# A change to a kernel

A Trainium2 kernel in raw Bass. Each change is traced through the code before it is run; then its result is given, and at the end why.

## The inputs

From the reference program:

~~~python
D_MODEL = 1024
BATCH = 1
SEQ = 1024
DEPTH = 2
HEAD_DIM = 64
A_HEADS = D_MODEL // 4 // HEAD_DIM
A_WIDTH = A_HEADS * HEAD_DIM
B_HEADS = D_MODEL // 2 // (2 * HEAD_DIM)
B_QK = B_HEADS * 2 * HEAD_DIM
B_V = B_HEADS * 2 * HEAD_DIM
C_WIDTH = D_MODEL // 4
MIX_WIDTH = A_WIDTH + B_V + C_WIDTH
IN_COLS = 3 * A_WIDTH + 2 * B_QK + B_V + 3 * C_WIDTH
SPLITS = (A_WIDTH, 2 * A_WIDTH, 3 * A_WIDTH,
          3 * A_WIDTH + B_QK, 3 * A_WIDTH + 2 * B_QK, 3 * A_WIDTH + 2 * B_QK + B_V,
          3 * A_WIDTH + 2 * B_QK + B_V + C_WIDTH, 3 * A_WIDTH + 2 * B_QK + B_V + 2 * C_WIDTH)
DILATED_PATTERNS = ((128, 1), (512, 4), (2048, 16))
Q_BLOCK = 128
CONV_WIDTH = 3
D_FF = ((8 * D_MODEL // 3 + 127) // 128) * 128
ROPE_THETA = 500000.0
ROPE_FRACTION = 4
NORM_EPS = 1e-6
SUBLN_EPS = 1e-5
kernel_name = "hybrid_dilated_diffattn_shortconv_block"
_drawn_inputs = setup_inputs
def setup_inputs(seed: int = 0) -> dict:
    key = jax.random.key(seed)
    ks = jax.random.split(key, 16)
    def nrm(k, shape, scale):
        return jax.random.normal(k, shape, jnp.float32) * scale
    return {
        "x": nrm(ks[0], (BATCH, SEQ, D_MODEL), 1.0),
        "positions": jnp.tile(jnp.arange(SEQ, dtype=jnp.int32)[None, :], (BATCH, 1)),
        "norm_mix_g": 1.0 + nrm(ks[1], (DEPTH, D_MODEL), 0.05),
        "w_in": nrm(ks[2], (DEPTH, D_MODEL, IN_COLS), D_MODEL ** -0.5),
        "lambda_q1": nrm(ks[3], (DEPTH, HEAD_DIM), 0.1),
        "lambda_k1": nrm(ks[4], (DEPTH, HEAD_DIM), 0.1),
        "lambda_q2": nrm(ks[5], (DEPTH, HEAD_DIM), 0.1),
        "lambda_k2": nrm(ks[6], (DEPTH, HEAD_DIM), 0.1),
        "subln_g": 1.0 + nrm(ks[7], (DEPTH, 2 * HEAD_DIM), 0.05),
        "conv_mix_w": nrm(ks[8], (DEPTH, CONV_WIDTH, C_WIDTH), CONV_WIDTH ** -0.5),
        "w_out": nrm(ks[9], (DEPTH, MIX_WIDTH, D_MODEL), MIX_WIDTH ** -0.5),
        "norm_ffn_g": 1.0 + nrm(ks[10], (DEPTH, D_MODEL), 0.05),
        "w_up": nrm(ks[11], (DEPTH, D_MODEL, 2 * D_FF), D_MODEL ** -0.5),
        "conv_ffn_w": nrm(ks[12], (DEPTH, CONV_WIDTH, D_FF), CONV_WIDTH ** -0.5),
        "w_down": nrm(ks[13], (DEPTH, D_FF, D_MODEL), D_FF ** -0.5),
        "final_g": 1.0 + nrm(ks[14], (D_MODEL,), 0.05),
    }
def setup_inputs(seed=0):
    import zlib
    import numpy as np
    out = dict(_drawn_inputs(seed))
    spreads = {}
    factors = {}
    for name, (base, spread) in spreads.items():
        noise = np.random.default_rng([zlib.crc32(name.encode()), seed]).standard_normal(out[name].shape)
        drawn = base * np.exp(spread * noise) if base else spread * noise
        out[name] = __import__('jax').numpy.asarray(drawn.astype(out[name].dtype))
    for name, factor in factors.items():
        out[name] = (out[name] * factor).astype(out[name].dtype)
    return out
~~~

## The kernel

This version passes the check below. Parts that the changes do not touch are left out, as marked.

~~~python
import math
from contextlib import ExitStack
import numpy as np
import concourse.bass as bass
import concourse.mybir as mybir
P = 128
D_MODEL = 1024
SEQ = 1024
DEPTH = 2
HEAD_DIM = 64
A_UNITS = D_MODEL // 4 // P
B_UNITS = D_MODEL // 2 // P
C_UNITS = D_MODEL // 4 // P
D_FF = ((8 * D_MODEL // 3 + 127) // 128) * 128
F_TILES = D_FF // P
KT = D_MODEL // P
QB = SEQ // P
HALF = 512
# ... lines 19 to 25 left out
NORM_EPS, SUBLN_EPS = 1e-6, 1e-5
# ... lines 27 to 40 left out
SUMMED_FFN, SUMMED = 5, 7
# ... lines 42 to 50 left out
SUMS = ("S1", "S3", "S2", "S4")
# ... lines 52 to 103 left out
FINAL = ATTENDING - 1
EARLY, OPENED = (0, 1, 2), (3, 4)
LATE = (5, 6, 7)
LATE_ORDER = ((5, 0), (6, 0), (7, 0), (7, 1), (6, 1), (5, 1))
NARROW = "narrow"
OUT_TILES = EARLY + OPENED + (NARROW,) + LATE + (LATE[0],)
OUT_ORDER = OPENED + EARLY + LATE
# ... lines 111 to 134 left out
    for layer in range(DEPTH):
# ... lines 136 to 151 left out
    blocks, products, downs = [], 0, 0
# ... lines 153 to 171 left out
    blocks = []
# ... lines 173 to 188 left out
def build(nc, x_t, positions, stream, vectors, first_g, rope, identity, causal, dilation, out_t):
# ... lines 190 to 193 left out
    summed = nc.dram_tensor("summed", (DEPTH, len(SUMS), F_TILES, P, HALF), f32, kind="Internal").ap()
# ... lines 195 to 198 left out
    with ctx:
        def sbuf(name, shape, dtype=f32):
            return ctx.enter_context(nc.sbuf_tensor(name, shape, dtype))
        def sem(name):
            return ctx.enter_context(nc.semaphore(name))
# ... lines 204 to 217 left out
        (x_hi, x_lo, prob, k_lo, v_cur, v_next, heads, rstd_all, cos_t, sin_t, dilated_mask, causal_mask) = shared(
            ("x_hi", [P, KT, SEQ], f32r), ("x_lo", [P, KT, SEQ], f32r), ("prob", [P, 2, 2, SEQ], f32),
            ("k_lo", [P, 2, SEQ], f32r), ("v_cur", [P, QB, P], f32), ("v_next", [P, SEQ], f32),
            ("heads", [P, QB, P], f32), ("rstd_all", [P, SEQ], f32), ("cos_t", [P, SEQ], f32),
            ("sin_t", [P, SEQ], f32), ("dilated_mask", [P, SEQ], f32), ("causal_mask", [P, SEQ], bf16))
        _, x_second = shared(("below_second", [P, 6, KT // 2, 2, HALF], f32), ("x_second", [P, 2, KT // 2, HALF], f32))
# ... lines 224 to 227 left out
        for name in ("B22", "T3", "T2", "T4", "B11", "B21", "T1"):
# ... lines 229 to 235 stand in the diff
        neg_top = sbuf("neg_top", [P, 2, 2])
        total_share = sbuf("total_share", [P, 2, 2, 2])
        total, share = total_share[:, 0, :, :], total_share[:, 1, :, :]
# ... lines 239 to 244 stand in the diff
            return tensor[:, n // 4, n % 4 // 2, n % 2 * HALF:(n % 2 + 1) * HALF]
# ... lines 246 to 259 left out
        lam, lam_exp = heads[:, 6, 0:2 * DEPTH], heads[:, 7, 0:2 * DEPTH]
        place, angle, turns = (heads[:, n, :] for n in range(2, 5))
        sine, cosine = heads[:, 0, :], heads[:, 1, :]
        squares = ((q_next[:, :], k_next[:, :], v_next[:, :], v_cur[:, :, :].rearrange("p b d -> p (b d)"),
                    padded[:, PAD:], prob[:, 0, 1, :], prob[:, 1, 0, :], prob[:, 1, 1, :]),
                   (q_next[:, :], k_next[:, :], heads[:, :, :].rearrange("p b d -> p (b d)"), rstd_all[:, :],
                    x_squares[:, :], more_x_squares[:, :], padded[:, PAD:]))
# ... lines 267 to 273 stand in the diff
        def bank(b, n=1):
            return ps[:, b:b + n, :].rearrange("p b t -> p (b t)")
        PROJ, SCORE, TURNED, HEAD = 0, 2, 6, 7
        CHAINED, SINGLE = (4, 5, 6, 7), (0, 1, 3, 2)
        UP_ADDED = (5, 6, 6, 7)
# ... lines 279 to 285 stand in the diff
        OPEN_BANKS = {OPENED[0]: (PROJ, PROJ + 1), OPENED[1]: (SCORE, SCORE + 2)}
        def groups(i, dilated):
            return [(j, b, min(4, i + 1 - b)) for b in range(0, i + 1, 4) for j in ((1, 0) if dilated else (0,))]
        def half_added(layer, m, t):
            return (layer + 1) * ADDS - (2 - t) * KT + m + 1
# ... lines 291 to 304 left out
        warm_ready = sem("warm_ready")
        pool_seq = sem("pool_seq")
        vectors_in, gain_in = sem("vectors_in"), sem("gain_in")
        eye_in, masks_in = sem("eye_in"), sem("masks_in")
# ... lines 309 to 312 left out
        lam_ready, lam_summed, lam_exped = sem("lam_ready"), sem("lam_summed"), sem("lam_exped")
        angle_ready, tables_free = sem("angle_ready"), sem("tables_free")
        dve_seq, act_seq = sem("dve_seq"), sem("act_seq")
        x_hi_ready, x_lo_ready = sem("x_hi_ready"), sem("x_lo_ready")
        half_done, evac_done = sem("half_done"), sem("evac_done")
        down_done, add_done = sem("down_done"), sem("add_done")
        block_raw, block_hi, block_ready = sem("block_raw"), sem("block_hi"), sem("block_ready")
        product_done, first_kept, combined = sem("product_done"), sem("first_kept"), sem("combined")
# ... lines 321 to 333 stand in the diff
        score_done, top_done = sem("score_done"), sem("top_done")
# ... lines 335 to 348 left out
        out_ready, out_done = sem("out_ready"), sem("out_done")
# ... lines 350 to 543 left out
        def _(pool):
# ... lines 545 to 681 left out
            def add_squares(rows, parts, m, other):
                combine(rows[m][:, parts], rows[m][:, parts], rows[other][:, parts], ALU.add)
            def sum_ffn(layer):
                rows = squares[1]
                for t in range(2):
                    pool.wait_ge(squares_ready[t], KT * (2 * layer + 1) + SUMMED_FFN)
                add_squares(rows, slice(0, SEQ), 0, 1)
                split()
                for m, other in ((2, 3), (0, 2), (0, 4)):
                    add_squares(rows, slice(0, SEQ), m, other)
                pool.sem_inc(pairs_ready, 1)
            def sum_last(t):
                for m in range(0, SUMMED - 1, 2):
                    pool.wait_ge(squares_ready[t], KT * 2 * DEPTH + m + 2)
# ... lines 696 to 707 stand in the diff
                        .then_inc(out_by_pool, 1)
# ... lines 709 to 717 left out
            def angles():
# ... lines 719 to 721 left out
                pool.tensor_scalar(angle, angle, turn_by[:, 0:1], None, ALU.mult).then_inc(pool_seq, 1)
# ... lines 723 to 806 left out
        def _(pe):
# ... lines 808 to 834 left out
            def project_half(n, t, b, between={}):
                s = ready(n)
                take_bank(b)
                for k in range(KT):
                    if k in between:
                        between[k]()
                    ended = three_pass(bank(b), s, slice(k * P, (k + 1) * P), x_hi[:, k, halves_of_t[t]],
                                       x_lo[:, k, halves_of_t[t]], k == 0, k == KT - 1)
                half_ends(b, ended)
            def out_rows(n, t, b, units, start, stop, between={}):
                s = slot_of(n)
                for u in units:
# ... lines 847 to 849 left out
                    ended = three_pass(bank(b), s, slice(u * P, (u + 1) * P), hi[:, halves_of_t[t]],
# ... lines 851 to 857 left out
            def rows_of_product(n, x, b, fresh=None, between={}, start=True, stop=True):
                hi, lo = x_blocks[x]
                for k in range(KT // 2):
# ... lines 861 to 868 left out
                    ended = block_pass(bank(b), n, k, hi[:, k, :], lo[:, k, :], start and k == 0,
                                       stop and k == KT // 2 - 1)
                return ended
# ... lines 872 to 874 left out
                rows_of_product(n, x, b, fresh).then_inc(product_done, 1)
# ... lines 876 to 882 stand in the diff
                        take_bank(b)
                    elif i == 5:
                        pe.wait_ge(first_out, 4 * layer + 1)
                    ended = rows_of_product(blocks[a], x, b, layer, between.get(i, {}), i in (0, 1, 4, 5), i in (2, 3, 6, 7))
                    if i:
                        ended.then_inc(product_done, 1)
# ... lines 889 to 965 left out
            def last_down(layer):
                blocks = [next_block() for _ in range(4)]
                def part(f, m, t, b):
                    return block_pass(bank(b), blocks[m // (KT // 2) * 2 + f], m % (KT // 2),
                                      mix_hi[f][:, halves_of_t[t]], mix_lo[f][:, halves_of_t[t]], f == 0, f == 1)
                pe.wait_ge(mix_ready, layer + 1)
                pe.wait_ge(add_done, half_added(layer, 0, 0) - 1)
                for f in range(2):
                    if f:
                        pe.wait_ge(last_lo, 2 * layer + 1)
                    for m, b in enumerate(ROW_BANKS):
                        if m % (KT // 2) == 0:
                            pe.wait_ge(block_ready, blocks[m // (KT // 2) * 2 + f] + 1)
                        if f == 0 and b in ADDED_UP:
                            pe.wait_ge(combined, PRODUCTS * ((layer + 1) * F_TILES - 1) + ADDED_UP[b])
                        ended = part(f, m, 0, b)
                        if f:
                            ended.then_inc(down_done, 1)
                last = layer == DEPTH - 1
                pe.wait_ge(last_lo, 2 * (layer + 1))
# ... lines 986 to 993 stand in the diff
                        b = ROW_BANKS[m]
                    if last and m >= len(RING):
                        pe.wait_ge(add_done, half_added(layer, m - len(RING), 1))
                    else:
                        pe.wait_ge(add_done, half_added(layer, ROW_BANKS.index(b), 0))
                    for f in range(2):
                        ended = part(f, m, 1, b)
# ... lines 1001 to 1054 stand in the diff
                def heads_of_x(i, t):
                    s, b = ready(tiles[i]), banks[i] + t
                    take_bank(b)
                    if fed is not None:
                        pe.wait_ge(add_done, half_added(fed, ROW_BANKS.index(b), 1))
                    for k in order:
                        w = slice(k * P, (k + 1) * P)
# ... lines 1062 to 1067 left out
                def rests_of_x(i, t):
                    for k in order:
# ... lines 1070 to 1072 left out
                        ended = pe.matmul(bank(banks[i] + t), w_hi[:, slot_of(tiles[i]), w], x_lo[:, k, halves_of_t[t]],
                                          start=False, stop=k == order[-1])
                    half_ends(banks[i] + t, ended)
# ... lines 1076 to 1080 left out
                if fed is not None:
# ... lines 1082 to 1103 stand in the diff
                    if g:
                        pe.wait_ge(top_done, 2 * (g - 1) + 2 - j)
                    for n in range(0, keys, HALF):
                        wide = min(HALF, keys - n)
                        out = ps[:, SCORE + 2 * j + n // HALF, 0:wide]
                        pe.matmul(out, q_split[:, j, queries], k_twice[:, j, n:n + wide], start=True, stop=False)
                        ended = pe.matmul(out, q_split[:, j, queries], k_lo[:, j, n:n + wide], start=False, stop=True)
                    ended.then_inc(score_done, 1)
            def turn_group(g, i, dilated, layer, u, n):
                j, b0, blocks = groups(i, dilated)[n]
# ... lines 1114 to 1119 left out
                for b in range(blocks):
                    ended = pe.transpose(ps[:, TURNED, b * P:(b + 1) * P], prob[:, g % 2, j, (b0 + b) * P:(b0 + b + 1) * P],
# ... lines 1122 to 1124 left out
            def attend_group(g, i, dilated, layer, u, n):
                j, b0, blocks = groups(i, dilated)[n]
# ... lines 1127 to 1150 left out
            def attention(layer):
# ... lines 1152 to 1162 left out
                for u in range(ATTENDING):
                    dilated = u < A_UNITS
                    for i in range(QB):
# ... lines 1166 to 1240 left out
                        for m in range(len(todo)):
# ... lines 1242 to 1245 left out
                            else:
                                ended = attend_group(g, i, dilated, layer, u, m)
                        if left is None:
                            ended.then_inc(head_done, 1)
            def out_projection(layer):
# ... lines 1251 to 1269 left out
                for n, m in enumerate(EARLY):
                    for t in range(2):
                        b = banks[(2 * n + t) % 4]
# ... lines 1273 to 1280 stand in the diff
                late[LATE[0], 1] = next_tile()
                for i, (m, t) in enumerate(LATE_ORDER):
# ... lines 1283 to 1285 left out
                    half_ends(b, out_rows(late[m, t], t, b, tuple(range(MIX_UNITS)), True, True, between.get((m, t), {})))
            for layer in range(DEPTH):
# ... lines 1288 to 1305 left out
        def _(act):
            seen = Seen()
            turned, block_at = [0], [0]
            def load_table(function):
                act.activation(warm[:, 0:1], warm[:, 1:2], function).then_inc(act_seq, 1)
                act.wait_ge(act_seq, seen(act_seq))
            def head_tile(m, t, by):
                act.activation(x_hi[:, m, halves_of_t[t]], h[:, m, halves_of_t[t]], ACT.Copy, scale=by)\
# ... lines 1314 to 1322 stand in the diff
                        act.wait_ge(x_in[t][m // 2], 16)
                        head_tile(m, t, gain[:, m:m + 1])
                    for m in range(KT):
                        square_tile(squares[0][m][:, halves_of_t[t]], m, t)
            def keep_first_product(layer, f):
# ... lines 1328 to 1331 left out
                act.activation(out, bank(STEADY[0][2]), ACT.Copy).then_inc(first_kept, 1)
# ... lines 1333 to 1337 left out
            def prepare_ffn(layer):
# ... lines 1339 to 1348 left out
                def round_row(x, k):
# ... lines 1350 to 1354 left out
                    act.activation(x_blocks[x][0][:, k, :], raw(x, k), ACT.Copy).then_inc(b_hi_ready, 1)
# ... lines 1356 to 1368 stand in the diff
                round_row("B22", 1)
# ... lines 1370 to 1374 left out
                for x, k in ROUNDED[ROUNDED.index(("B12", 0)):ROUNDED.index(("T2", 0))]:
# ... lines 1376 to 1398 left out
            def prepare_next(layer):
                for t in range(2):
                    for m in range(KT):
                        act.wait_ge(add_done, half_added(layer, m, t))
                        head_tile(m, t, gain_of(layer, V_NEXT_G, m))
                    for m in range(KT):
# ... lines 1405 to 1421 stand in the diff
                act.activation(turned_groups[turned[0] % 2][:, 0:size], ps[:, TURNED, 0:size], ACT.Copy)\
                   .then_inc(turned_out, 1)
                turned[0] += 1
            def keep_v():
                act.wait_ge(v_turned, seen(v_turned))
                flat = v_cur[:, :, :].rearrange("p b d -> p (b d)")
                for t in range(2):
                    act.activation(flat[:, halves_of_t[t]], bank(IDLE[t]), ACT.Copy).then_inc(v_kept, 1)
# ... lines 1430 to 1442 left out
            def keep_first(layer):
                part = halves_of_t[0]
# ... lines 1445 to 1466 left out
            def keep_head(g, i, u):
# ... lines 1468 to 1470 left out
                if dilated:
                    for j in range(2):
                        act.activation(heads[:, i, HEAD_DIM * j:HEAD_DIM * (j + 1)],
                                       ps[:, HEAD, HEAD_DIM * j:HEAD_DIM * (j + 1)], ACT.Copy,
                                       scale=share[:, g % 2, j:j + 1]).then_inc(head_out, 1)
                else:
                    act.activation(heads[:, i, :], ps[:, HEAD, 0:P], ACT.Copy, scale=share[:, g % 2, 0:1])\
                       .then_inc(head_out, 1)
                    act.activation(ps[:, HEAD, P:2 * P], ps[:, HEAD, 0:P], ACT.Square,
                                   scale=share[:, g % 2, 0:1], accum_out=head_sums[:, u // FINAL, i:i + 1]).then_inc(head_out, 1)
            def scale_heads(layer):
                heads = heads_of(PENULTIMATE)
                act.wait_ge(roots_ready, layer + 1)
                for b in range(QB):
                    act.activation(heads[:, b, :], heads[:, b, :], ACT.Copy, scale=rs[:, 2, b:b + 1]).then_inc(act_seq, 1)
                act.wait_ge(act_seq, seen(act_seq, QB))
                act.sem_inc(heads_ready, 1)
            def split_second_channel(layer):
                act.wait_ge(half_done, layer * LAYER_HALVES + PROJECTED)
                act.wait_ge(conv_done, (layer + 1) * C_UNITS)
# ... lines 1491 to 1498 stand in the diff
                    dilated = u < A_UNITS
# ... lines 1500 to 1622 left out
            act.dma_start(gain[:, :], first_g).then_inc(gain_in, 16)
# ... lines 1624 to 1630 stand in the diff
            act.dma_start(causal_mask[:, :], causal).then_inc(masks_in, 16)
            act.dma_start(dilated_mask[:, :], dilation).then_inc(masks_in, 16)
            act.wait_ge(angle_ready, seen(angle_ready))
            for wave, out in ((turns, sine), (place, cosine)):
# ... lines 1635 to 1648 stand in the diff
                    if what == "up":
# ... lines 1650 to 1662 left out
        def _(dve):
            seen = Seen()
            half, downs, sums = [0], [0], [0]
# ... lines 1666 to 1718 left out
            def add_part_b(layer, pair):
                add_rows(CHAINED, (0, 1, False))
                tap(layer, 2 * pair + 2, 2)
                dve.sem_inc(conv_ready, 1)
# ... lines 1723 to 1726 left out
            def rest_of_first():
                dve.wait_ge(hi_ready, seen(hi_ready))
                hi, lo = mixed_halves["B11"]
                dve.tensor_tensor(lo, k_next[:, 0:HALF], hi.bitcast(f32), ALU.subtract).then_inc(b1_rested, 1)
# ... lines 1731 to 1733 left out
            def add_half(t, m, b):
                dve.wait_ge(down_done, downs[0] + 1)
# ... lines 1736 to 1747 stand in the diff
                dve.wait_ge(dve_seq, seen(dve_seq))
                dve.tensor_scalar(y.bitcast(i32), y.bitcast(i32), -1.0, float(0x5F3759DF), ALU.mult, ALU.add)\
                   .then_inc(dve_seq, 1)
                dve.wait_ge(dve_seq, seen(dve_seq))
                for _ in range(3):
                    dve.scalar_tensor_tensor(t, y, -0.5, mean, ALU.mult, ALU.mult).then_inc(dve_seq, 1)
                    dve.wait_ge(dve_seq, seen(dve_seq))
                    dve.tensor_tensor(t, t, y, ALU.mult).then_inc(dve_seq, 1)
                    dve.wait_ge(dve_seq, seen(dve_seq))
                    dve.scalar_tensor_tensor(y, t, 1.5, y, ALU.add, ALU.mult).then_inc(dve_seq, 1)
                    dve.wait_ge(dve_seq, seen(dve_seq))
                return y
            def partial(norm, t, first):
                part, rows = halves_of_t[t], squares[norm % 2]
                if first > 1:
                    dve.wait_ge(pairs_ready, {1: 1, 3: 2}[norm])
                for m in range(first, KT):
                    dve.wait_ge(squares_ready[t], KT * norm + m + 1)
                    other = rows[m][:, part] if m < len(rows) else bank(LAST_SQUARES[t])
                    added = dve.tensor_tensor(rows[0][:, part], other, rows[0][:, part], ALU.add)
                    if m < KT - 1:
# ... lines 1769 to 1790 stand in the diff
                dve.stream_shuffle(shuffled[:, part], x[:, part], swap).then_inc(dve_seq, 1)
                dve.wait_ge(dve_seq, seen(dve_seq))
                dve.tensor_tensor(shuffled[:, part], shuffled[:, part], sin_t[:, part], ALU.mult).then_inc(dve_seq, 1)
                dve.wait_ge(dve_seq, seen(dve_seq))
                if between is not None:
                    between()
                dve.tensor_tensor(x[:, part], x[:, part], cos_t[:, part], ALU.mult).then_inc(dve_seq, 1)
                dve.wait_ge(dve_seq, seen(dve_seq))
                dve.tensor_tensor(x[:, part], x[:, part], shuffled[:, part], ALU.add).then_inc(done, 1)
# ... lines 1800 to 1910 left out
            def attention(layer):
                attended = layer * ATTENDING
# ... lines 1913 to 1920 stand in the diff
                    dve.wait_ge(tables_in, 16 * 4)
                rotate(q_next, first, first_rotated)
# ... lines 1923 to 1929 stand in the diff
                for t in range(2):
                    evacuate(t, v_next[:, :], THIRD[t])
# ... lines 1932 to 1999 left out
            def first_blocks(layer):
                norm, rows = 2 * layer + 1, range(KT // 2)
                def take(x, k):
# ... lines 2003 to 2005 left out
                    dve.scalar_tensor_tensor(raw(x, k), h[:, m, halves_of_t[t]], gain_of(layer, V_FFN_G, m),
                                             bank(NORM[t]), ALU.mult, ALU.mult).then_inc(xn_ready, 1)
# ... lines 2008 to 2016 left out
                       .then_inc(b_lo_ready, 1)
# ... lines 2018 to 2029 stand in the diff
                    rest("B11", k)
                add_late(4)
                for k in rows:
# ... lines 2033 to 2045 stand in the diff
                        take(x, k)
                        rest(x, k - 1)
                    if after:
                        take(after, 0)
                        rest(x, rows[-1])
                form("T3", 0, "B22", "B12", ALU.subtract)
                rest("B12", rows[-1])
# ... lines 2053 to 2175 left out
            def next_norm(layer):
                dve.wait_ge(add_done, (layer + 1) * ADDS - 2 * KT)
                for t in range(2):
                    for m, b in enumerate(ROW_BANKS):
# ... lines 2180 to 2188 stand in the diff
                    for m in some:
                        dve.scalar_tensor_tensor(h[:, m, halves_of_t[t]], h[:, m, halves_of_t[t]],
                                                 gain_of(DEPTH - 1, V_NEXT_G, m), bank(NORM[t]),
                                                 ALU.mult, ALU.mult).then_inc(out_ready, 1)
                def add_ends(some):
                    for m in some:
                        add_half(1, m, RING[m % len(RING)])
                dve.wait_ge(add_done, DEPTH * ADDS - 2 * KT)
# ... lines 2197 to 2211 stand in the diff
                for layer in range(DEPTH):
                    c = slice(V_NEG_LAM, V_NEG_LAM + 1)
                    dve.tensor_tensor(vec[:, layer, c], lam_exp[:, 2 * layer + 1:2 * layer + 2],
                                      lam_exp[:, 2 * layer:2 * layer + 1], ALU.subtract).then_inc(dve_seq, 1)
# ... lines 2216 to 2219 left out
                    dve.tensor_tensor(vec[:, layer, V_SUBLN_SCALED:V_SUBLN_SCALED + 1],
# ... lines 2221 to 2228 stand in the diff
            dve.memset(sin_t[:, :], 0.0).then_inc(dve_seq, 1)
# ... lines 2230 to 2232 left out
            dve.sem_inc(tables_free, 1)
# ... lines 2234 to 2236 left out
            for layer in range(DEPTH):
                for n in range(2):
                    c = V_LAMBDA + 2 * n
                    dve.tensor_tensor(lam[:, 2 * layer + n:2 * layer + n + 1], vec[:, layer, c:c + 1],
                                      vec[:, layer, c + 1:c + 2], ALU.mult).then_inc(dve_seq, 1)
                    dve.wait_ge(dve_seq, seen(dve_seq))
            dve.sem_inc(lam_ready, 1)
# ... lines 2244 to 2253 stand in the diff
                feed(layer)
                if layer < DEPTH - 1:
# ... lines 2256 to 2269 left out
    for layer in range(DEPTH):
# ... lines 2271 to 2297 left out
    for layer in range(DEPTH):
# ... lines 2299 to 2331 left out
~~~

## The check

Each version is built for the chip and then run in the instruction-level simulator with its race detector on. The run must end, and the outputs must be finite and agree with the reference within bounds. A version can fail by a data race, a semaphore race, a deadlock, NaN or inf, wrong values, a read of memory that it has not written, or a refusal by the build. The simulator fills memory that was never written with NaN and refuses most reads of bytes that still belong to an earlier tile.

## Change 1, to the kernel above

~~~diff
--- before.py
+++ after.py
@@ -229,7 +229,7 @@
             x_blocks[name] = (sbuf(name + "_hi", [P, KT // 2, HALF], f32r), sbuf(name + "_lo", [P, KT // 2, HALF], f32r))
         x_blocks["B12"] = x_blocks["T4"]
         more_stage = sbuf("more_stage", [P, F_SLOTS - W_SLOTS, D_MODEL])
-        eye, ones = sbuf("eye", [P, P]), sbuf("ones", [P, P])
+        eye, means = sbuf("eye", [P, P]), sbuf("means", [P, P])
         padded = sbuf("padded", [P, PAD + SEQ])
         vec = sbuf("vec", [P, DEPTH, NV])
         gain = sbuf("gain", [P, KT])
@@ -239,6 +239,7 @@
         head_sums = sbuf("head_sums", [P, 2, QB])
         factor = sbuf("factor", [P, 2])
         warm = sbuf("warm", [P, 2])
+        norm_eps = sbuf("norm_eps", [P, 1])
         rs = sbuf("rs", [P, 3, QB])
         ps = ctx.enter_context(nc.psum_tensor("ps", [P, 8, HALF], f32))
         def mix_piece(tensor, n):
@@ -267,7 +268,6 @@
         last_rstd = rstd_all
         scaled = [[prob[:, 0, 0, 0:HALF], prob[:, 0, 0, HALF:], cos_t[:, 0:HALF]], [sin_t[:, 0:HALF], sin_t[:, HALF:]]]
         final_heads = v_next[:, :].rearrange("p (b d) -> p b d", d=P)
-        diagonal = squares[0][0]
         turned_groups = (padded[:, PAD:PAD + HALF], padded[:, PAD + HALF:])
         low, high = slice(0, HEAD_DIM), slice(HEAD_DIM, P)
         halves_of_t = (slice(0, HALF), slice(HALF, SEQ))
@@ -279,7 +279,6 @@
         SPARE = SCORE + 2
         IDLE = (SCORE + 1, SCORE + 3)
         ROW_BANKS, RING = (4, 5, 6, 7, 0, 1, 3, 2), (4, 5, 0, 1)
-        UNREAD, LAST_AGAIN = 6, 7
         NORM, THIRD, LAST_SQUARES = (SCORE, SCORE + 1), (TURNED, HEAD), (TURNED, HEAD)
         CHAIN = (4, 5, 6, 7)
         ADDED_UP = {0: 3, 1: 4, 3: 6, 2: 7}
@@ -321,13 +320,11 @@
         xn_ready, b_hi_ready, b_lo_ready = sem("xn_ready"), sem("b_hi_ready"), sem("b_lo_ready")
         t1_made, t1_lo_ready = sem("t1_made"), sem("t1_lo_ready")
         b21_kept, first_out = sem("b21_kept"), sem("first_out")
-        sums_read = sem("sums_read")
-        spread_again = sem("spread_again")
         tables_saved, tables_back = sem("tables_saved"), sem("tables_back")
         squares_ready, pairs_ready = [sem(f"squares_ready{t}") for t in range(2)], sem("pairs_ready")
         partial_ready, sum_done = sem("partial_ready"), sem("sum_done")
         zeros_ready = sem("zeros_ready")
-        diag_ready, spread_done, rstd_ready = sem("diag_ready"), sem("spread_done"), sem("rstd_ready")
+        sqrt_done, roots_done, rstd_ready = sem("sqrt_done"), sem("roots_done"), sem("rstd_ready")
         next_ready, hi_kept, cur_ready = sem("next_ready"), sem("hi_kept"), sem("cur_ready")
         first_rotated, first_hi_kept, first_ready = sem("first_rotated"), sem("first_hi_kept"), sem("first_ready")
         v_turned, v_kept = sem("v_turned"), sem("v_kept")
@@ -696,12 +693,13 @@
                     add_squares(squares[0], halves_of_t[t], m, m + 1)
                     if m and not (t and m == SUMMED - 3):
                         add_squares(squares[0], halves_of_t[t], 0, m)
-                if not t:
-                    pool.wait_ge(squares_ready[t], KT * 2 * DEPTH + SUMMED)
-                    add_squares(squares[0], halves_of_t[t], 0, SUMMED - 1)
+                    if t and m == SUMMED - 5:
+                        pool.sem_inc(pairs_ready, 1)
+                pool.wait_ge(squares_ready[t], KT * 2 * DEPTH + SUMMED)
+                add_squares(squares[0], halves_of_t[t], SUMMED - 3 if t else 0, SUMMED - 1)
                 pool.sem_inc(pairs_ready, 1)
             def last_rows(t):
-                pool.wait_ge(rstd_ready, 2 * DEPTH + t + 1)
+                pool.wait_ge(rstd_ready, t + 1)
                 for n, m in enumerate(ROWS_BY_POOL[t]):
                     pool.wait_ge(scaled_ready, t * len(ROWS_BY_POOL[0]) + n + 1)
                     pool.tensor_tensor(h[:, m, halves_of_t[t]], scaled[t][n], last_rstd[:, halves_of_t[t]], ALU.mult)\
@@ -876,7 +874,7 @@
             def first_products(layer):
                 blocks = {name: next_block() for name in PLAIN_BLOCKS}
                 block_at[0] += PRODUCTS - len(PLAIN_BLOCKS)
-                between = {0: {2: lambda: sum_last_row(layer)}, 2: {0: lambda: spread(1)}}
+                between = {0: {2: lambda: sum_last_row(layer)}}
                 for i, (a, x, b) in enumerate(PLAIN):
                     pe.wait_ge(block_ready, blocks[a] + 1)
                     if i < 2:
@@ -986,8 +984,6 @@
                 for m in range(KT):
                     if last and m == 4:
                         sum_end(0)
-                    if last and m == 7:
-                        spread(0)
                     if last:
                         b = RING[m % len(RING)]
                     else:
@@ -1001,54 +997,29 @@
                     ended.then_inc(down_done, 1)
                 if last:
                     sum_end(1)
-                    for m in range(2):
-                        for f in range(2):
-                            part(f, m, 1, UNREAD)
-                    spread(1)
-                    pe.matmul(bank(LAST_AGAIN), ones[:, :], diagonal[:, HALF:], start=True, stop=True)\
-                      .then_inc(spread_again, 1)
+            def mean(t, row, start, stop):
+                return pe.matmul(bank(NORM[t]), means[:, :], row[:, halves_of_t[t]], start=start, stop=stop)
             def sum_squares(t):
                 pe.wait_ge(partial_ready, seen(partial_ready))
-                for b in range(QB // 2):
-                    block_of_t = slice(t * HALF + b * P, t * HALF + (b + 1) * P)
-                    ended = pe.matmul(ps[:, NORM[t], b:b + 1], squares[0][0][:, block_of_t], ones[:, 0:1],
-                                      start=True, stop=True)
-                ended.then_inc(sum_done, 1)
+                mean(t, squares[0][0], True, True).then_inc(sum_done, 1)
             def sum_end(t):
-                def add(rows, out):
-                    for b in range(QB // 2):
-                        block_of_t = slice(t * HALF + b * P, t * HALF + (b + 1) * P)
-                        for m in rows:
-                            ended = pe.matmul(ps[:, out, b:b + 1], squares[0][m][:, block_of_t], ones[:, 0:1],
-                                              start=m == rows[0], stop=m == rows[-1])
-                    ended.then_inc(sum_done, 1)
                 pe.wait_ge(pairs_ready, DEPTH + t + 1)
+                if not t:
+                    pe.wait_ge(add_done, half_added(DEPTH - 1, KT - 1, 0))
+                mean(t, squares[0][0], True, False)
                 if t:
-                    pe.wait_ge(squares_ready[t], KT * (2 * DEPTH + 1) - 1)
-                    add((0, SUMMED - 3, SUMMED - 1), NORM[t])
+                    pe.wait_ge(pairs_ready, DEPTH + 3)
+                    mean(t, squares[0][SUMMED - 3], False, False)
                 pe.wait_ge(squares_ready[t], KT * (2 * DEPTH + 1))
-                add((SUMMED,) if t else (0, SUMMED), LAST_AGAIN if t else NORM[t])
+                mean(t, squares[0][SUMMED], False, True).then_inc(sum_done, 1)
             def sum_first_rows(layer):
                 pe.wait_ge(partial_ready, seen(partial_ready))
                 pe.wait_ge(squares_ready[1], KT * (2 * layer + 2) - 1)
-                rows = [squares[1][p] for p in (0, OUT_ORDER.index(LATE_ORDER[4][0]))]
-                for b in range(QB // 2):
-                    for row in rows:
-                        ended = pe.matmul(ps[:, NORM[1], b:b + 1], row[:, HALF + b * P:HALF + (b + 1) * P], ones[:, 0:1],
-                                          start=row is rows[0], stop=row is rows[-1])
-                ended.then_inc(sum_done, 1)
+                mean(1, squares[1][0], True, False)
+                mean(1, squares[1][OUT_ORDER.index(LATE_ORDER[4][0])], False, False)
             def sum_last_row(layer):
                 pe.wait_ge(squares_ready[1], KT * (2 * layer + 2))
-                pe.wait_ge(sums_read, layer + 1)
-                row = squares[1][OUT_ORDER.index(LATE_ORDER[5][0])]
-                for b in range(QB // 2):
-                    ended = pe.matmul(ps[:, NORM[1], b:b + 1], row[:, HALF + b * P:HALF + (b + 1) * P], ones[:, 0:1],
-                                      start=True, stop=True)
-                ended.then_inc(sum_done, 1)
-            def spread(t):
-                pe.wait_ge(diag_ready, seen(diag_ready))
-                pe.matmul(bank(NORM[t]), ones[:, :], diagonal[:, halves_of_t[t]], start=True, stop=True)\
-                  .then_inc(spread_done, 1)
+                mean(1, squares[1][OUT_ORDER.index(LATE_ORDER[5][0])], False, True).then_inc(sum_done, 1)
             def start_normed(order, fed=None):
                 tiles = (next_tile(), next_tile())
                 banks = (PROJ, SPARE)
@@ -1082,22 +1053,17 @@
                     sum_squares(0)
                 else:
                     pe.wait_ge(lam_ready, seen(lam_ready))
-                    pe.matmul(ps[:, HEAD, 0:2 * DEPTH], ones[:, :], lam[:, :], start=True, stop=True)\
+                    pe.matmul(ps[:, HEAD, 0:2 * DEPTH], means[:, :], lam[:, :], start=True, stop=True)\
                       .then_inc(lam_summed, 1)
                 rests_of_x(0, 1)
                 heads_of_x(1, 1)
-                if fed is not None:
-                    spread(0)
-                else:
+                if fed is None:
                     sum_squares(0)
                 rests_of_x(1, 1)
                 n = next_tile()
-                if fed is not None:
-                    project_half(n, 0, THIRD[0], {6: lambda: sum_squares(1)})
-                else:
-                    project_half(n, 0, THIRD[0], {2: lambda: sum_squares(1), 5: lambda: spread(0)})
+                project_half(n, 0, THIRD[0], {6 if fed is not None else 2: lambda: sum_squares(1)})
                 pe.wait_ge(lam_exped, 1)
-                project_half(n, 1, THIRD[1], {4 if fed is not None else 6: lambda: spread(1)})
+                project_half(n, 1, THIRD[1])
             def scores(g, i):
                 keys, queries = (i + 1) * P, slice(i * P, (i + 1) * P)
                 for j in (1, 0):
@@ -1273,8 +1239,7 @@
                         take_bank(b)
                         half_ends(b, three_pass(bank(b), s, slice(m * P, (m + 1) * P), x_hi[:, FINAL, halves_of_t[t]],
                                                 x_lo[:, FINAL, halves_of_t[t]], True, True))
-                between = {(7, 1): {4: lambda: sum_squares(0)}, (6, 1): {2: lambda: spread(0)},
-                           (5, 1): {5: lambda: sum_first_rows(layer)}}
+                between = {(7, 1): {4: lambda: sum_squares(0)}, (5, 1): {5: lambda: sum_first_rows(layer)}}
                 late = {}
                 for m in LATE:
                     late[m, 0] = late[m, 1] = next_tile()
@@ -1314,9 +1279,12 @@
                    .then_inc(x_hi_ready, 1)
             def square_tile(out, m, t):
                 act.activation(out, h[:, m, halves_of_t[t]], ACT.Square).then_inc(squares_ready[t], 1)
-            def keep_rstd(norm, t):
-                act.wait_ge(spread_done, 2 * norm + t + 1)
-                act.activation(rstd_all[:, halves_of_t[t]], bank(NORM[t]), ACT.Copy).then_inc(rstd_ready, 1)
+            def root_of_mean(t, out):
+                act.wait_ge(sum_done, seen(sum_done))
+                act.activation(out, bank(NORM[t]), ACT.Sqrt, bias=norm_eps[:, 0:1]).then_inc(sqrt_done, 1)
+            def keep_last_rstd(t):
+                act.wait_ge(roots_done, 4 * DEPTH + t + 1)
+                act.activation(last_rstd[:, halves_of_t[t]], bank(NORM[t]), ACT.Copy).then_inc(rstd_ready, 1)
             def prepare_loaded():
                 for t in range(2):
                     for m in range(KT):
@@ -1356,13 +1324,18 @@
                 def round_rows(x):
                     for k in range(KT // 2):
                         round_row(x, k)
+                load_table(ACT.Sqrt)
                 for n in range(4):
+                    if n == 3:
+                        root_of_mean(0, bank(NORM[0]))
                     square_late(n)
                 round_rows("B11")
                 square_late(4)
                 round_rows("B21")
                 square_late(5)
                 for k in range(KT // 2):
+                    if k == 2:
+                        root_of_mean(1, bank(NORM[1]))
                     act.wait_ge(b_lo_ready, rested(layer, "B21", k))
                     act.activation(kept_b21[:, k, :], raw("B21", k), ACT.Copy).then_inc(b21_kept, 1)
                 round_row("B22", 0)
@@ -1405,17 +1378,24 @@
                         square_tile(squares[0][m][:, halves_of_t[t]], m, t)
             def prepare_last():
                 layer = DEPTH - 1
-                for t in range(2):
-                    for m in range(KT):
-                        act.wait_ge(add_done, half_added(layer, m, t))
-                        square_tile(squares[0][m][:, halves_of_t[t]], m, t)
-                        if t and m == KT - 2:
-                            keep_rstd(2 * DEPTH, 0)
+                def scale_rows(t):
                     for n, m in enumerate(ROWS_BY_POOL[t]):
                         act.activation(scaled[t][n], h[:, m, halves_of_t[t]], ACT.Copy,
                                        scale=gain_of(layer, V_NEXT_G, m)).then_inc(scaled_ready, 1)
-                act.wait_ge(spread_again, 1)
-                act.activation(last_rstd[:, HALF:], bank(LAST_AGAIN), ACT.Copy).then_inc(rstd_ready, 1)
+                for t in range(2):
+                    for m in range(KT):
+                        if t and m == KT - 1:
+                            keep_last_rstd(0)
+                            scale_rows(1)
+                        act.wait_ge(add_done, half_added(layer, m, t))
+                        square_tile(squares[0][m][:, halves_of_t[t]], m, t)
+                        if t and m == KT // 2 - 1:
+                            root_of_mean(0, bank(NORM[0]))
+                    if not t:
+                        scale_rows(0)
+                        load_table(ACT.Sqrt)
+                root_of_mean(1, bank(NORM[1]))
+                keep_last_rstd(1)
             def keep_turned(g, i, dilated, n):
                 size = groups(i, dilated)[n][2] * P
                 act.wait_ge(turned_done, turned[0] + 1)
@@ -1491,8 +1471,6 @@
                 act.activation(x_hi[:, C1, :], h[:, C1, :], ACT.Copy).then_inc(mix_hi_done, 1)
             def attention(layer):
                 attended = layer * ATTENDING
-                if layer:
-                    load_table(ACT.Exp)
                 keep_first(layer)
                 exps(step_of(layer, 0, 0), 0)
                 for u in range(ATTENDING):
@@ -1624,7 +1602,7 @@
             act.dma_start(place.bitcast(i32), positions).then_inc(pos_in, 16)
             act.dma_start(turn_by[:, :], rope).then_inc(pos_in, 16)
             act.dma_start(eye[:, :], identity).then_inc(eye_in, 16)
-            act.wait_ge(warm_ready, 1)
+            act.wait_ge(warm_ready, 2)
             load_table(ACT.Copy)
             act.wait_ge(gain_in, 16)
             prepare_loaded()
@@ -1635,14 +1613,16 @@
                 act.activation(out, wave, ACT.Sin).then_inc(act_seq, 1)
                 act.wait_ge(act_seq, seen(act_seq))
             act.wait_ge(lam_summed, seen(lam_summed))
-            act.activation(lam_exp[:, :], ps[:, HEAD, 0:2 * DEPTH], ACT.Exp).then_inc(lam_exped, 1)
+            act.activation(lam_exp[:, :], ps[:, HEAD, 0:2 * DEPTH], ACT.Exp, scale=float(D_MODEL)).then_inc(lam_exped, 1)
             act.wait_ge(tables_free, 1)
             for head in (0, HEAD_DIM):
                 for table, source in ((sin_t, sine), (cos_t, cosine)):
                     act.dma_start(table[head:head + ROPE_DIMS, :], source).then_inc(tables_in, 16)
             for layer in range(DEPTH):
-                keep_rstd(2 * layer, 0)
-                keep_rstd(2 * layer, 1)
+                load_table(ACT.Sqrt)
+                for t in range(2):
+                    root_of_mean(t, rstd_all[:, halves_of_t[t]])
+                load_table(ACT.Exp)
                 attention(layer)
                 prepare_ffn(layer)
                 for what, n in feed_forward():
@@ -1736,12 +1716,9 @@
                 dve.tensor_tensor(h[:, m, halves_of_t[t]], bank(b), h[:, m, halves_of_t[t]], ALU.add)\
                    .then_inc(add_done, 1)
                 downs[0] += 1
-            def rsqrt(sums, width, eps, room, others=None):
+            def rsqrt(sums, width, eps, room):
                 mean, t, y = room
-                if others is None:
-                    dve.tensor_scalar(mean, sums, 1.0 / width, eps, ALU.mult, ALU.add).then_inc(dve_seq, 1)
-                else:
-                    dve.scalar_tensor_tensor(mean, sums, 1.0 / width, others, ALU.mult, ALU.add).then_inc(dve_seq, 1)
+                dve.tensor_scalar(mean, sums, 1.0 / width, eps, ALU.mult, ALU.add).then_inc(dve_seq, 1)
                 dve.wait_ge(dve_seq, seen(dve_seq))
                 dve.tensor_scalar(y.bitcast(i32), mean.bitcast(i32), 1, None, ALU.arith_shift_right)\
                    .then_inc(dve_seq, 1)
@@ -1769,22 +1746,13 @@
                         added.then_inc(dve_seq, 1)
                         dve.wait_ge(dve_seq, seen(dve_seq))
                 added.then_inc(partial_ready, 1)
-            def first_sums():
-                n = QB // 2
-                dve.wait_ge(sum_done, seen(sum_done))
-                dve.tensor_scalar(rs[:, 2, 0:n], ps[:, NORM[1], 0:n], 1.0 / D_MODEL, NORM_EPS, ALU.mult, ALU.add)\
-                   .then_inc(sums_read, 1)
-                dve.wait_ge(sums_read, seen(sums_read))
-                return rs[:, 2, 0:n]
-            def roots(t, others=None, summed=None):
-                dve.wait_ge(sum_done, seen(sum_done))
-                n = QB // 2
-                room = (rs[:, 0, 0:n], rs[:, 1, 0:n], ps[:, NORM[t], P:P + n])
-                y = rsqrt(ps[:, NORM[t] if summed is None else summed, 0:n], D_MODEL, NORM_EPS, room, others)
-                blocks = [P, QB // 2, P]
-                dve.tensor_tensor(diagonal[:, halves_of_t[t]].rearrange("p (b q) -> p b q", q=P),
-                                  eye[:, :].unsqueeze(1).broadcast_to(blocks), y.unsqueeze(2).broadcast_to(blocks),
-                                  ALU.mult).then_inc(diag_ready, 1)
+            def roots_kept(t):
+                dve.wait_ge(sqrt_done, seen(sqrt_done))
+                part = rstd_all[:, halves_of_t[t]]
+                dve.reciprocal(part, part).then_inc(roots_done, 1)
+            def roots_in_bank(t):
+                dve.wait_ge(sqrt_done, seen(sqrt_done))
+                dve.reciprocal(bank(NORM[t]), bank(NORM[t])).then_inc(roots_done, 1)
             def rotate(x, part=slice(0, SEQ), done=next_ready, between=None):
                 swap = [p ^ (ROPE_DIMS // 2) for p in range(32)]
                 dve.wait_ge(evac_done, half[0])
@@ -1913,8 +1881,8 @@
                 first, second = halves_of_t
                 evacuate(0, q_next[:, :], PROJ)
                 evacuate(0, k_next[:, :], SPARE)
+                roots_kept(1)
                 if layer:
-                    roots(1)
                     dve.wait_ge(h_saved[5], 16 * layer)
                     dve.wait_ge(tables_back, 32 * layer)
                 else:
@@ -1923,7 +1891,7 @@
                 dve.wait_ge(first_rotated, 2 * layer + 1)
                 rotate(k_next, first, first_rotated)
                 keep_k(attended, first, 2 * layer + 2)
-                dve.wait_ge(rstd_ready, seen(rstd_ready))
+                dve.wait_ge(roots_done, 4 * layer + 2)
                 evacuate(1, q_next[:, :], PROJ + 1)
                 evacuate(1, k_next[:, :], SPARE + 1)
                 keep_rests(attended, first, 4 * layer + 2, first_ready)
@@ -2018,12 +1986,12 @@
                 def add_late(n):
                     add_out(layer, *LATE_ORDER[n], PROJ + n % 2)
                 partial(norm, 0, SUMMED_FFN)
-                roots(0)
+                roots_in_bank(0)
                 add_late(3)
                 dve.wait_ge(squares_ready[1], KT * norm + SUMMED_FFN + 1)
                 dve.tensor_tensor(squares[1][0][:, HALF:], bank(LAST_SQUARES[1]), squares[1][0][:, HALF:], ALU.add)\
                    .then_inc(partial_ready, 1)
-                dve.wait_ge(spread_done, 2 * norm + 1)
+                dve.wait_ge(roots_done, 2 * norm + 1)
                 for k in rows:
                     take("B11", k)
                 for k in rows:
@@ -2033,13 +2001,12 @@
                     take("B21", k)
                 rest("B21", 0)
                 rest("B21", 1)
-                others = first_sums()
                 add_late(5)
                 rest("B21", 2)
                 rest("B21", 3)
-                roots(1, others)
+                roots_in_bank(1)
                 dve.wait_ge(b_lo_ready, rested(layer, "B21", rows[-1]))
-                dve.wait_ge(spread_done, 2 * norm + 2)
+                dve.wait_ge(roots_done, 2 * norm + 2)
                 take("B22", 0)
                 for x, after in (("B22", "B12"), ("B12", None)):
                     for k in rows[1:]:
@@ -2180,9 +2147,9 @@
                         add_half(t, m, b)
                     absorb(t, range(KT), lambda m: gain_of(layer, V_NEXT_G, m))
                 partial(2 * layer + 2, 0, 1)
-                roots(0)
+                roots_kept(0)
                 partial(2 * layer + 2, 1, 1)
-                dve.wait_ge(rstd_ready, seen(rstd_ready))
+                dve.wait_ge(roots_done, 4 * (layer + 1) + 1)
             def last_norm():
                 rows = [[m for m in range(KT) if m not in ROWS_BY_POOL[t]] for t in range(2)]
                 def out(t, some):
@@ -2197,15 +2164,18 @@
                 for m, b in enumerate(ROW_BANKS):
                     add_half(0, m, b)
                 add_ends((0, 1, 2, 3))
-                roots(0)
-                add_ends((4, 5, 6))
-                dve.wait_ge(rstd_ready, 2 * DEPTH + 1)
+                roots_in_bank(0)
+                add_ends((4,))
+                dve.wait_ge(roots_done, 4 * DEPTH + 1)
                 out(0, rows[0][:1])
+                add_ends((5,))
+                out(0, rows[0][1:2])
+                add_ends((6,))
+                out(0, rows[0][2:4])
                 add_ends((7,))
-                out(0, rows[0][1:3])
-                roots(1, first_sums(), LAST_AGAIN)
-                out(0, rows[0][3:])
-                dve.wait_ge(spread_done, 2 * 2 * DEPTH + 2)
+                out(0, rows[0][4:])
+                roots_in_bank(1)
+                dve.wait_ge(roots_done, 4 * DEPTH + 2)
                 out(1, rows[1])
             def lambdas():
                 dve.wait_ge(lam_exped, seen(lam_exped))
@@ -2221,8 +2191,9 @@
                                       vec[:, layer, V_SUBLN:V_SUBLN + 1],
                                       vec[:, layer, V_ONE_LESS:V_ONE_LESS + 1], ALU.mult).then_inc(dve_seq, 1)
                     dve.wait_ge(dve_seq, seen(dve_seq))
+            dve.memset(norm_eps[:, :], NORM_EPS).then_inc(warm_ready, 1)
             dve.memset(warm[:, :], 1.0).then_inc(warm_ready, 1)
-            dve.memset(ones[:, :], 1.0).then_inc(dve_seq, 1)
+            dve.memset(means[:, :], 1.0 / D_MODEL).then_inc(dve_seq, 1)
             dve.wait_ge(dve_seq, seen(dve_seq))
             dve.memset(padded[:, 0:PAD], 0.0).then_inc(dve_seq, 1)
             dve.wait_ge(dve_seq, seen(dve_seq))
@@ -2244,10 +2215,8 @@
             partial(0, 0, 1)
             absorb(1, range(KT), g_of)
             partial(0, 1, 1)
-            dve.wait_ge(eye_in, 16)
-            roots(0)
-            roots(1)
-            dve.wait_ge(rstd_ready, seen(rstd_ready))
+            roots_kept(0)
+            dve.wait_ge(roots_done, 1)
             for layer in range(DEPTH):
                 attention(layer)
                 out_projection(layer)
~~~

### Trace

1. Hunks in order.
- `ones` becomes `means`; `norm_eps` [P,1] is added; `diagonal`, `UNREAD` and `LAST_AGAIN` go.
- Semaphores `sums_read`, `spread_again`, `diag_ready` and `spread_done` become `sqrt_done` and `roots_done`.
- Pool: `sum_last` has one more `pairs_ready` increment; `last_rows` waits `rstd_ready` at t+1.
- PE: column sums and spreads become `mean` matmuls into `NORM` banks 2 and 3.
- ACT: `root_of_mean`, `keep_last_rstd`, reordered `prepare_last`, table loads, `warm_ready` 2, `lam_exp` scale 1024.
- DVE: `roots_kept`, `roots_in_bank`, new waits, reordered `last_norm`, two memsets, and `eye_in` wait removed.

2. Are the new constants right and written first? `means` holds 1/1024, so a matmul against squares leaves the mean in all 128 rows of a bank. The output is 512 fp32 columns, one bank. The lambda sums come out over 1024, and `scale=float(D_MODEL)` restores them exactly. `norm_eps` is set before `warm`, both increment `warm_ready`, and ACT waits for 2. `means` is followed by a `dve_seq` wait, before `lam_ready` and `partial_ready`, on which PE waits. Closed. `norm_eps` itself holds 4 bytes per partition.

3. Do the `roots_done` counts match? `roots_kept(0)` gives 1, and DVE waits 1. `attention(0)` gives 2; wait 4*0+2=2. `first_blocks(0)` gives 3 and 4; norm=1, waits 3 and 4. `next_norm(0)` gives 5; wait 5. Layer 1 gives 6, 7, 8; waits 6, 7, 8. `last_norm` gives 9 and 10; waits 4*2+1=9 and 10. ACT waits the same 9 and 10. `sum_done` and `sqrt_done` each run 1 to 10 in matching order. Closed.

4. Does `sum_last` count every row once? For t=0, row 0 gathers rows 1 to 6 and `pairs_ready` becomes 3. `sum_end(0)` waits 3, then takes row 0 and row 7. For t=1: m=0 gives r0+=r1; m=2 gives r2+=r3 and r0+=r2, and since `SUMMED - 5` is 2, the count becomes 4. m=4 gives r4+=r5, then r4+=r6, count 5. `sum_end(1)` waits 4 for r0, 5 for r4, then takes r7. All eight rows are summed. How `combine` orders its write before `pool.sem_inc` is in left-out lines.

5. Can the middle norm deadlock? `LATE_ORDER` n=0..2 are the t=0 rows. ACT squares these, then `root_of_mean(0)` stands at n==3 before `square_late(3)`. DVE's `roots_in_bank(0)` stands before `add_late(3)`, so ACT does not need that add first. PE gives `sum_done` 3 within (7,1) after `partial(norm, 0, SUMMED_FFN)`. For t=1, ACT squares row 5 after `add_late(5)`, and `root_of_mean(1)` at k==2 needs only rests 0 and 1 of B21. PE's `sum_last_row` is in product 0. No cycle in these lines. The mean for t=1 is open in bank 3 from `sum_first_rows` to `sum_last_row`, start=True only on its first matmul; `first_sums` no longer has to read a partial result.

6. In the attention norms, ACT reads bank 2 or 3 and writes `rstd_all[:, halves_of_t[t]]`; DVE takes the reciprocal in place after `sqrt_done`. ACT may write half 1 while DVE works on half 0: disjoint bytes, and DVE does not read the bank. `lam_exped` still guards bank 7 before `project_half(n, 1, THIRD[1])`. Closed.

7. Can the last norm deadlock? PE's m=0..3 wait for t=0 adds. `sum_end(0)` at m==4 additionally waits `half_added(DEPTH - 1, KT - 1, 0)`, so bank 2, whose `ROW_BANKS` index is 7, has been drained. DVE has done `add_ends((0, 1, 2, 3))`, so ACT gets through its m=3 square and `root_of_mean(0)`. DVE then makes `roots_done` 9. PE goes on to m=4..7, each needing adds 0..3. ACT's m=6 needs add 6, which DVE makes without waiting for `keep_last_rstd`. No cycle.

8. Does `scale_rows(1)`, now before the m=7 wait, read a row still to be added? It reads the rows of `ROWS_BY_POOL[1]`, whose values are left out. Rows 0 to 6 have been waited for; row 7 would race. This stays undecided.

9. Who reads bank 2 after `roots_done` 9? DVE: `dve.wait_ge(roots_done, 4 * DEPTH + 1)`, then `out(0, ...)`, with `bank(NORM[t])` as an operand. ACT: `act.wait_ge(roots_done, 4 * DEPTH + t + 1)`, then `act.activation(last_rstd..., bank(NORM[t]), ACT.Copy)`. Is there an order between these? ACT reaches the copy after the square of row 6, so after add 6. DVE goes straight from `add_ends((6,))` to `out(0, rows[0][2:4])`, reading bank 2. It waits for no `rstd_ready`. The two reads of bank 2 can overlap, over all four quadrants.

10. For t=1 it is more direct. `roots_in_bank(1)` makes count 10. DVE passes its wait for 10 and runs `out(1, rows[1])`, six reads of bank 3; ACT passes its wait for 10 and copies bank 3. Both are released by the same increment, and no later semaphore separates them. The Trainium skill's PSUM page says that two different engines on one bank and quadrant at once raise `PSUM_COLLISION`, ScalarE-read with VectorE-read included, and that colliding reads mostly return wrong data. The hardware does not arbitrate.

11. The removed lines kept these apart. For t=0, DVE waited `rstd_ready` at 2*DEPTH+1, which is after ACT's copy. For t=1, PE spread a second time into `LAST_AGAIN`, bank 7, which ACT copied while DVE read bank 3. The change drops both the wait and the second bank. Equal read data does not remove a bank conflict.

12. Another removed guard: `dve.wait_ge(eye_in, 16)`. PE's transposes may use `eye`; formerly `diag_ready` carried that order to PE. Whether PE has its own `eye_in` wait is in left-out lines, so nothing is claimed. `rstd_ready` is 1 then 2 for Pool, agreeing with `t + 1`.

13. Weighing. The arithmetic, counts and progress hold. The fault ranked first is the unordered pair of ACT and DVE accesses to bank 3 after `roots_done` 10, with the same pair on bank 2 possible earlier. The remaining doubt is whether the detector treats two reads of a bank as a conflict, as the chip does. `ROWS_BY_POOL` and `eye` are secondary and point to the same class. The forecast is a PSUM bank conflict in the final norm.

Verdict before the run: it fails with a data race (chance of passing: 37 in 100).

### Result

The version failed with a data race.

~~~text
PsumBankConflict: PSUM bank conflict (core 0): Activation READ(ps) and the earlier DVE READ(ps) both use PSUM bank 2, partitions 0-31, and nothing orders them: the earlier instruction is DVE instruction #2478 and engine Activation is only synchronized with DVE instructions through #2474.
Prior Instruction I-27303 : DVE TensorScalarPtr out=[dt.float32@h_set+4096:[[8192, 128], [1, 512]]] in=[dt.float32@h_set+4096:[[8192, 128], [1, 512]], dt.float32@vec_set+183:[[194, 128], [1, 1]], dt.float32@ps_set+1024:[[4096, 128], [1, 512]]] op0=AluOpType.mult reverse0=False op1=AluOpType.mult reverse1=False apply_transpose=False is_tensor_scalar_addr=False is_scalar_tensor_tensor=True is_tensor_tensor_scan=False negate_second_output=False  update:S[out_ready]++1
Current Instruction I-22082 : ACT Activation wait:S[roots_done]>=9 out=[dt.float32@rstd_all_set:[[1024, 128], [1, 512]]] in=[dt.float32@ps_set+1024:[[4096, 128], [1, 512]], 0, 1, 0] func=ActivationFunctionType.Copy  update:S[rstd_ready]++1
  Fi
~~~

## Trying a fix

Step 9 found it: the current instruction is `keep_last_rstd(0)` (`roots_done` >= 9), the prior one, DVE #2478, `out(0, ...)` on row 4, both reading bank 2. Step 10's bank 3 pair needs the same cure: `out` must wait for `rstd_ready`, with ACT's first copy moved earlier.

~~~diff
--- before.py
+++ after.py
@@ -1386,5 +1386,4 @@
                     for m in range(KT):
                         if t and m == KT - 1:
-                            keep_last_rstd(0)
                             scale_rows(1)
                         act.wait_ge(add_done, half_added(layer, m, t))
@@ -1392,4 +1391,5 @@
                         if t and m == KT // 2 - 1:
                             root_of_mean(0, bank(NORM[0]))
+                            keep_last_rstd(0)
                     if not t:
                         scale_rows(0)
@@ -2167,5 +2167,5 @@
                 roots_in_bank(0)
                 add_ends((4,))
-                dve.wait_ge(roots_done, 4 * DEPTH + 1)
+                dve.wait_ge(rstd_ready, 1)
                 out(0, rows[0][:1])
                 add_ends((5,))
@@ -2176,5 +2176,5 @@
                 out(0, rows[0][4:])
                 roots_in_bank(1)
-                dve.wait_ge(roots_done, 4 * DEPTH + 2)
+                dve.wait_ge(rstd_ready, 2)
                 out(1, rows[1])
             def lambdas():
~~~

Each ACT copy waits for `roots_done` 9 or 10 and raises `rstd_ready` to 1 or 2 before DVE reads that bank, so both pairs are ordered. DVE makes each reciprocal before it waits, and the moved copy needs only adds 0 to 3, so no cycle arises. No buffer is added. The remaining risk is `scale_rows(1)` reading row 7 before its add, if `ROWS_BY_POOL[1]` holds it. A pass is likely. Chance of passing: 88 in 100.

The patched version passed the check.

The pass confirms that the `out` reads of banks 2 and 3 are ordered after ACT's copies; the patched version was not run on a chip. The fault is cured. DVE gives up starting `out` beside the copy. In the forecast, "before DVE reads that bank" holds for `out`; the in-place reciprocal reads it earlier. "needs only adds 0 to 3" omits half 0's adds and `roots_done` 9. Neither wait, nor the moved copy, was tested alone.

## Why change 1 failed

The deciding rule is on the Trainium skill's PSUM page: a ScalarE read and a VectorE read of one bank and quadrant at the same time collide, even on the same data. Before the change, `dve.wait_ge(rstd_ready, 2 * DEPTH + 1)` protected half 0, and the copy out of `LAST_AGAIN` protected half 1. A chip would raise the error and mostly read wrong data when the two reads overlap; not run.

The trace in hindsight. Steps 9 to 11 decided it: step 9 found the reported pair on bank 2, and step 11 named the protections that were removed.

Step 13 ranked the bank 3 pair first and named the bank 2 pair as possible earlier. Both are faults of the code; the run stopped on bank 2. The bank 3 pair was not reached, and the patched version orders both.

The result settles the doubt on read against read: the detector counts it. Step 8 rested on the left-out `ROWS_BY_POOL`; the early `scale_rows(1)` stands in the patched version too, as does the dropped `eye_in` wait of step 12, so the check objects to neither. Step 4 left `combine` open, also unchanged there.

To carry over. When a PSUM bank is kept as a shared operand and a wait or a second copy in another bank is dropped, list every engine released by the same count and check that even two reads of the bank by ScalarE and VectorE are ordered where they share a quadrant.
